# A change to a kernel

A Trainium2 kernel in raw Bass. Each change is traced through the code before it is run; then its result is given, and at the end why.

## The inputs

From the reference program:

~~~python
D_MODEL = 1024
BATCH = 1
SEQ = 512
DEPTH = 1
CHUNK = 64
GMLP_BLOCK = 128
GMLP_GROUPS = 8
GMLP_WIDTH = D_MODEL
GMLP_GROUP_WIDTH = GMLP_WIDTH // GMLP_GROUPS
HEAD_DIM = 64
N_HEADS = D_MODEL // HEAD_DIM
N_KV_HEADS = 4
WINDOW = 128
WINDOW_CHUNKS = WINDOW // CHUNK
ATTN_WIDTH = N_HEADS * HEAD_DIM
KV_WIDTH = N_KV_HEADS * HEAD_DIM
IN_SPLITS = (GMLP_WIDTH, GMLP_WIDTH, ATTN_WIDTH, KV_WIDTH, KV_WIDTH, D_MODEL, D_MODEL)
IN_WIDTH = sum(IN_SPLITS)
N_GROUPS = 4
EXPERTS_PER_GROUP = 8
N_EXPERTS = N_GROUPS * EXPERTS_PER_GROUP
TOP_K = 2
D_EXPERT = D_MODEL // 2
EPS = 1e-6
NEG_INF = -1e30
kernel_name = "hybrid_gmlp_swa_hmoe_block"
_drawn_inputs = setup_inputs
def setup_inputs(seed: int = 0) -> dict:
    key = jax.random.key(seed)
    ks = jax.random.split(key, 24)
    f32 = jnp.float32
    L = DEPTH
    def nrm(k, shape, scale):
        return jax.random.normal(k, shape, f32) * scale
    return {
        "x": nrm(ks[0], (BATCH, SEQ, D_MODEL), 1.0),
        "norm_mix_g": 1.0 + nrm(ks[1], (L, D_MODEL), 0.02),
        "w_in": nrm(ks[2], (L, D_MODEL, IN_WIDTH), D_MODEL ** -0.5),
        "gate_bias": nrm(ks[3], (L, 2 * D_MODEL), 0.1),
        "gmlp_ln_g": 1.0 + nrm(ks[4], (L, GMLP_WIDTH), 0.02),
        "gmlp_ln_b": nrm(ks[5], (L, GMLP_WIDTH), 0.02),
        "gmlp_w_s": nrm(ks[6], (L, GMLP_GROUPS, GMLP_BLOCK, GMLP_BLOCK), 0.5 * GMLP_BLOCK ** -0.5),
        "gmlp_b_s": 1.0 + nrm(ks[7], (L, GMLP_GROUPS, GMLP_BLOCK), 0.1),
        "attn_sinks": nrm(ks[8], (L, N_HEADS), 0.5),
        "w_branch_a": nrm(ks[9], (L, GMLP_WIDTH, D_MODEL), GMLP_WIDTH ** -0.5),
        "w_branch_b": nrm(ks[10], (L, ATTN_WIDTH, D_MODEL), ATTN_WIDTH ** -0.5),
        "w_out": nrm(ks[11], (L, D_MODEL, D_MODEL), D_MODEL ** -0.5),
        "norm_ffn_g": 1.0 + nrm(ks[12], (L, D_MODEL), 0.02),
        "w_router_group": nrm(ks[13], (L, D_MODEL, N_GROUPS), D_MODEL ** -0.5),
        "b_router_group": nrm(ks[14], (L, N_GROUPS), 0.01),
        "w_router_expert": nrm(ks[15], (L, D_MODEL, N_EXPERTS), D_MODEL ** -0.5),
        "b_router_expert": nrm(ks[16], (L, N_EXPERTS), 0.01),
        "w_gate": nrm(ks[17], (L, N_EXPERTS, D_MODEL, D_EXPERT), D_MODEL ** -0.5),
        "w_up": nrm(ks[18], (L, N_EXPERTS, D_MODEL, D_EXPERT), D_MODEL ** -0.5),
        "w_down": nrm(ks[19], (L, N_EXPERTS, D_EXPERT, D_MODEL), D_EXPERT ** -0.5),
        "norm_final_g": 1.0 + nrm(ks[20], (D_MODEL,), 0.02),
    }
def setup_inputs(seed=0):
    import zlib
    import numpy as np
    out = dict(_drawn_inputs(seed))
    spreads = {}
    factors = {'gmlp_ln_g': 3.913,
     'gmlp_ln_b': 4.912,
     'attn_sinks': 3.509,
     'b_router_group': 4.166,
     'b_router_expert': 3.314,
     'norm_final_g': 2.95}
    for name, (base, spread) in spreads.items():
        noise = np.random.default_rng([zlib.crc32(name.encode()), seed]).standard_normal(out[name].shape)
        drawn = base * np.exp(spread * noise) if base else spread * noise
        out[name] = __import__('jax').numpy.asarray(drawn.astype(out[name].dtype))
    for name, factor in factors.items():
        out[name] = (out[name] * factor).astype(out[name].dtype)
    return out
~~~

## The kernel

This version passes the check below. Parts that the changes do not touch are left out, as marked.

~~~python
from collections import namedtuple
from contextlib import ExitStack
import numpy as np
import concourse.bass as bass
from concourse import mybir
F32 = mybir.dt.float32
F32R = mybir.dt.float32r
BF16 = mybir.dt.bfloat16
I32 = mybir.dt.int32
ALU = mybir.AluOpType
ACT = mybir.ActivationFunctionType
AX = mybir.AxisListType
P = 128
# ... lines 14 to 17 left out
def build_block(nc, x, norm_mix_g, w_in, gate_bias, gmlp_ln_g, gmlp_ln_b, gmlp_w_s, gmlp_b_s,
# ... lines 19 to 21 left out
    _, SEQ, D = x.shape
    TT = SEQ // P
    KT = D // P
    GROUPS = gmlp_w_s.shape[1]
    H = attn_sinks.shape[1]
    KVW = (w_in.shape[2] - 5 * D) // 2
    HD = D // H
    KVH = KVW // HD
    REP = H // KVH
# ... lines 31 to 34 left out
    DE = w_gate.shape[3]
# ... lines 36 to 65 left out
    xnT_hi = at("xnT_hi", [P, KT, SEQ], F32R, 0)
    xnT_lo = at("xnT_lo", [P, KT, SEQ], F32R, 16)
    v_tok = at("v_tok", [P, TT, D], F32, 32)
# ... lines 69 to 75 left out
    ln_g = at("ln_g", [P, D], F32, 80)
    ln_b = at("ln_b", [P, D], F32, 84)
# ... lines 78 to 80 left out
    x_tok = at("x_tok", [P, TT, D], F32, 96)
    xn_tok = at("xn_tok", [P, TT, D], F32, 112)
# ... lines 83 to 86 left out
    raw = [at(f"raw{b}", [P, 2048], F32, 128 + 8 * b) for b in range(2)]
    whi = [at(f"whi{b}", [P, 2048], F32R, 144 + 8 * b) for b in range(2)]
# ... lines 89 to 99 left out
    ident = at("ident", [P, P], F32, 218)
    small = at("small", [P, 220], F32, 218.5)
# ... lines 102 to 110 left out
    y_hi = at("y_hi", [P, D], F32R, 136)
    y_lo = at("y_lo", [P, D], F32R, 140)
    h_tok = at("h_tok", [P, TT, D], F32, 176)
    ffn_g = at("ffn_g", [P, D], F32, 192)
# ... lines 115 to 128 left out
    final_g = at("final_g", [P, D], F32, 208)
    result = at("result", [P, TT, D], F32, 32)
    square_of = at("square_of", [P, 8, 512], F32, 0)
    taken = [0]
    def col(n):
        taken[0] += n
        assert taken[0] <= 220
        return small[:, taken[0] - n:taken[0]]
    mix_g, gate_b, ffn_gT, final_gT, sinks = col(KT), col(2 * KT), col(KT), col(KT), col(2 * REP)
    mean_sq, rstd, root_work = col(TT), col(TT), col(TT)
    ln_stats, ln_mv = col(TT * 12), col(TT * 2)
    neg_max, sink_e, denom = ([col(REP) for _ in range(2)] for _ in range(3))
    eps_col, x_root = col(1), col(TT)
    w_first, w_second, row_both = col(TT), col(TT), col(2 * TT)
    row_first, row_second = row_both[:, 0:TT], row_both[:, TT:2 * TT]
    row_weight = [col(1) for _ in range(2)]
# ... lines 145 to 162 left out
    earlier = at("earlier", [P, P], BF16, 199)
# ... lines 164 to 173 left out
    with ctx:
        bank = [ctx.enter_context(nc.psum_tensor(f"bank{i}", [P, 512], F32)) for i in range(8)]
        def sem(name):
            return ctx.enter_context(nc.semaphore(name))
        WIDE, TALL = 4, 8
        units = []
        def raw_view(c, kt):
            return raw[c % 2][:, :].rearrange("p (k n) -> p k n", k=kt)
        def add_unit(kt, moves):
            c = len(units)
            units.append([(dst(raw_view(c, kt)), src) for dst, src in moves])
        whole = lambda v: v
        for n in range(2):
            for kh in range(2):
                add_unit(WIDE, [(whole, w_in[0, kh * 512:(kh + 1) * 512, D + n * 512:D + (n + 1) * 512]
                                 .rearrange("(k p) n -> p k n", p=P))])
        for u in range(4):
            moves = []
            for m in range(2):
                for s in range(2):
                    head = 8 * (u // 2) + 4 * s + 2 * (u % 2) + m
                    moves.append((lambda v, m=m, s=s: v[:, :, m * P + s * HD:m * P + (s + 1) * HD],
                                  w_in[0, :, 2 * D + head * HD:2 * D + (head + 1) * HD]
# ... lines 197 to 200 left out
        tall(w_in[0], 3 * D)
        tall(w_in[0], 3 * D + KVW)
        for u in range(4):
            tall(w_in[0], u * 256)
        for u in range(4):
            tall(w_in[0], 3 * D + 2 * KVW + u * 256)
            tall(w_branch_a[0], u * 256)
        for u in range(4):
            tall(w_in[0], 4 * D + 2 * KVW + u * 256)
            by_head = w_branch_b[0].rearrange("(p s r q) n -> s q p r n", p=2, s=2, r=REP, q=HD)
            moves = []
            for s in range(2):
                for pp in range(2):
                    moves.append((lambda v, s=s, pp=pp: v[s * HD:(s + 1) * HD, pp * REP:(pp + 1) * REP, :],
                                  by_head[s, :, pp, :, u * 256:(u + 1) * 256]))
            add_unit(TALL, moves)
        for n in range(2):
            for kh in range(2):
                add_unit(WIDE, [(whole, w_out[0, kh * 512:(kh + 1) * 512, n * 512:(n + 1) * 512]
                                 .rearrange("(k p) n -> p k n", p=P))])
        ZV, Q, KVA, ZU, GA, GB, WO = 0, 4, 8, 10, 14, 22, 30
# ... lines 222 to 228 stand in the diff
        unit_loaded = [sem("unit_loaded0"), sem("unit_loaded1")]
        hi_split, lo_split = sem("hi_split"), sem("lo_split")
        half_used = sem("half_used")
# ... lines 232 to 238 stand in the diff
        wsT_psum, wsT_ready, ln_ready = sem("wsT_psum"), sem("wsT_ready"), sem("ln_ready")
        va_psum, va_ready, kT_cleared = sem("va_psum"), sem("va_ready"), sem("kT_cleared")
        sv_done, sp_ready = sem("sv_done"), sem("sp_ready")
        alibi_ready, scores_done, scores_read, negmax_ready = (
            sem(n) for n in ("alibi_ready", "scores_done", "scores_read", "negmax_ready"))
        exp_done, probs_ready, turned, probsT_ready = (
            sem(n) for n in ("exp_done", "probs_ready", "turned", "probsT_ready"))
        pv_done, att_ready, merged_ready, h_ready = (
            sem(n) for n in ("pv_done", "att_ready", "merged_ready", "h_ready"))
        dve_step = sem("dve_step")
        hsq_summed, hg_ready, hgT_psum, hgT_a, hgT_b, rstd_ready = (
            sem(n) for n in ("hsq_summed", "hg_ready", "hgT_psum", "hgT_a", "hgT_b", "rstd_ready"))
        hn_hi_ready, hn_lo_ready = sem("hn_hi_ready"), sem("hn_lo_ready")
        router_scaled, logits_done, hgT_c = sem("router_scaled"), sem("logits_done"), sem("hgT_c")
        logits_ready = sem("logits_ready")
        route_sub, route_exp, picked_ready, choices_spread, ranks_done, routed = (
            sem(n) for n in ("route_sub", "route_exp", "picked_ready", "choices_spread", "ranks_done", "routed"))
        slot_loaded = [sem(f"slot_loaded{s}") for s in range(4)]
        over_slot_loaded = [sem(f"over_slot_loaded{s}") for s in range(4)]
        over_pair_free = sem("over_pair_free")
# ... lines 259 to 261 left out
        main = Line(*(sem(name) for name in Line._fields))
        over = Line(*(sem("over_" + name) for name in Line._fields))
        ysq_summed, y_gained, out_stored = sem("ysq_summed"), sem("y_gained"), sem("out_stored")
        final_g_psum, final_g_ready = sem("final_g_psum"), sem("final_g_ready")
        y_mean_ready, y_root_ready = sem("y_mean_ready"), sem("y_root_ready")
        y_rstd_ready, last_spread = sem("y_rstd_ready"), sem("last_spread")
        result_low, result_high = sem("result_low"), sem("result_high")
        ranks_read, first_onehot, first_weights = sem("ranks_read"), sem("first_onehot"), sem("first_weights")
        ordered, spare_loaded = sem("ordered"), sem("spare_loaded")
        gate_half_done, up_half_done, down_half_done = (sem(f"{name}_half_done") for name in ("gate", "up", "down"))
        last_loaded = [sem(f"last_loaded{c}") for c in range(4)]
        def wait_unit_used(eng, c):
            if c < Q:
                if c % 2 == 0:
                    eng.wait_ge(half_used, c // 2 + 1)
# ... lines 277 to 285 left out
            elif c % 2 == 0:
                eng.wait_ge(half_used, 3 + (c - WO) // 2)
# ... lines 288 to 298 left out
        FINAL_TOKENS = ((0, 1), (1, 2), (2, 4))
# ... lines 300 to 312 left out
        def _(sp):
            def load_unit(c):
                if c >= 2:
                    sp.wait_ge(hi_split, c - 1)
                    sp.wait_ge(lo_split, c - 1)
                for dst, src in units[c]:
                    sp.dma_start(dst, src).then_inc(unit_loaded[c % 2], 16)
            def flat(w, e):
                return w[0, e].rearrange("(p c) n -> p (c n)", p=P)
            def load_half(k, s, w, e, half):
                part = slice(half * 4 * DE, (half + 1) * 4 * DE)
                sp.dma_start(R[2 * (k % 4) + s][:, part].rearrange("p (a n) -> p a n", a=1),
                             w[0, bass.ds(e, 1), :, :].rearrange("a (p c) n -> p a (c n)", p=P)[:, :, part]
                             ).then_inc(slot_loaded[k % 4], 16)
            def load_step(slot, w, e0, e1, loaded=slot_loaded):
                for s, e in enumerate((e0, e1)):
                    sp.dma_start(R[2 * slot + s][:, :].rearrange("p (a n) -> p a n", a=1),
# ... lines 330 to 338 stand in the diff
                             (ln_b[:, :], gmlp_ln_b[0].partition_broadcast(P)),
                             (gate_bs[:, :, :], gmlp_b_s[0].partition_broadcast(P)),
                             (sinks[0:HD, :].rearrange("q (p r) -> q p r", p=2), by_side[0].partition_broadcast(HD)),
                             (sinks[HD:P, :].rearrange("q (p r) -> q p r", p=2), by_side[1].partition_broadcast(HD))):
                sp.dma_start(dst, src).then_inc(consts_loaded, 16)
            for c in range(2, UNITS - 2):
                load_unit(c)
# ... lines 346 to 358 left out
            load_unit(UNITS - 2)
# ... lines 360 to 362 left out
            load_unit(UNITS - 1)
# ... lines 364 to 388 left out
            for i in range(1, ITERS):
# ... lines 390 to 398 left out
                for m, w in enumerate((w_gate, w_up, w_down)):
                    if i == 1 and m == 0:
                        continue
                    for a in range(n_e // 2):
                        k = step_at[i, m, a]
                        i4, m4, _ = steps[k - 4]
                        if k in PARTED:
# ... lines 406 to 424 left out
                            continue
                        sp.wait_ge(DONE[m4], i4 + 1)
                        if k < LAST_STEPS[0]:
                            load_step(k % 4, w, chosen[2 * a], chosen[2 * a + 1])
                            continue
                        if k == LAST_STEPS[0]:
                            continue
                        for part, (c0, c1, n0, n1) in enumerate(LAST_PARTS):
                            for s in range(4):
                                sp.dma_start(R[2 * (LAST_STEPS[s // 2] % 4) + s % 2][:, :]
# ... lines 435 to 437 left out
                                             ).then_inc(last_loaded[part], 16)
# ... lines 439 to 444 left out
        def _(pool):
            pool.memset(ident[:, :], 0.0).then_inc(ident_made, 1)
            pool.wait_ge(ident_made, 1)
            pool.affine_select(out=ident[:, :], in_=ident[:, :], compare_op=ALU.not_equal, fill=1.0, base=0,
# ... lines 449 to 465 left out
            pool.iota(turns[:, :, 0:4], pattern=[[4, RUNS], [1, 4]], base=HEAVY, channel_multiplier=0,
                      allow_small_or_imprecise_dtypes=True).then_inc(route_iotas_made, 1)
            pool.iota(turns[:, :, 4:], pattern=[[HEAVY_RUN, RUNS], [1, HEAVY_RUN]], base=0, channel_multiplier=0,
                      allow_small_or_imprecise_dtypes=True).then_inc(route_iotas_made, 1)
            pool.wait_ge(route_iotas_made, 9)
            pool.affine_select(out=earlier[:, :], in_=all_ones[:, :], compare_op=ALU.is_gt, fill=0.0, base=0,
# ... lines 472 to 486 stand in the diff
                return pe.matmul(dst, lo_w, hi_x, start=False, stop=stop)
            def wide_unit(c, kh, xT_hi, xT_lo, done, before_last=None):
                pe.wait_ge(lo_split, c + 1)
                w_h = whi[c % 2][:, :].rearrange("p (k n) -> p k n", k=WIDE)
                w_l = wlo[c % 2][:, :].rearrange("p (k n) -> p k n", k=WIDE)
                for t in range(TT):
# ... lines 493 to 496 left out
                    if c >= WO and kh == 0 and c >= WO + 2:
                        pe.wait_ge(h_ready, 2 * (c - WO) - 3 + t)
                    for k in range(WIDE):
                        kk = kh * WIDE + k
                        if c == WO and t == TT - 1 and k == 0:
                            pe.wait_ge(gate_used, 24)
# ... lines 503 to 509 stand in the diff
                        pe.matmul(dst, xT_hi[:, kk, ts], w_h[:, k, :], start=first, stop=False)
                        pe.matmul(dst, xT_hi[:, kk, ts], w_l[:, k, :], start=False, stop=False)
                        mm = pe.matmul(dst, xT_lo[:, kk, ts], w_h[:, k, :], start=False, stop=last)
                    if kh == 1:
                        mm.then_inc(done, 1)
                if kh == 0:
                    mm.then_inc(half_used, 1)
            def first_unit():
# ... lines 518 to 540 stand in the diff
                w_h = whi[c % 2][:, :].rearrange("p (k n) -> p k n", k=TALL)
                w_l = wlo[c % 2][:, :].rearrange("p (k n) -> p k n", k=TALL)
                ms = slice(m * P, (m + 1) * P)
                for k in range(KT):
                    mm = three(dst, w_h[:, k, ms], w_l[:, k, ms], xT_hi[:, k, :], xT_lo[:, k, :],
                               k == 0, k == KT - 1)
                mm.then_inc(done, 1)
            def act_tile(c, m, a):
                pe.wait_ge(act_tile_read, a - 1)
                tall_tile(c, m, bank[a % 2][:, :], xnT_hi, xnT_lo, act_tile_done)
            def attention_slot(s):
                if s < STEPS:
                    pair, n = step_of(s)
# ... lines 554 to 560 left out
                    for r in range(REP):
                        for side in range(2):
                            mm = pe.matmul(bank[3 + s % 2][side * HD:(side + 1) * HD, r * P + lo:(r + 1) * P],
                                           qT[:, pair * REP + r, n * HD:(n + 1) * HD],
                                           kT[side][:, pair, (n - 1) * HD + lo:(n + 1) * HD], start=True, stop=True)
                    mm.then_inc(scores_done, 1)
                if 3 <= s < STEPS + 3:
                    pair, n = step_of(s - 3)
                    pe.wait_ge(probsT_ready, s - 2)
                    pe.wait_ge(att_ready, s - 3)
                    keys = slice(0, P if n else HD)
                    values = va_odd[keys, n // 2 - 1, :] if n and n % 2 == 0 else va_even[keys, n // 2, :]
                    for side in range(2):
                        kv = 2 * pair + side
# ... lines 575 to 577 left out
                if 2 <= s < STEPS + 2:
                    _, n = step_of(s - 2)
                    keys = slice(0 if n else HD, P)
# ... lines 581 to 583 left out
                    for r in range(REP):
                        mm = pe.transpose(bank[5 + s % 2][0:P if n else HD, r * P:(r + 1) * P], probs[s % 2][:, r, keys], ident[:, :])
                    mm.then_inc(turned, 1)
            for c in range(ZV, Q):
                if c == ZV:
                    first_unit()
                    continue
                wide_unit(c, c % 2, xnT_hi, xnT_lo, act_tile_done)
                if c == 1:
                    pe.wait_ge(consts_loaded, 16 * 6)
                    for g in range(GROUPS):
                        mm = pe.transpose(bank[6 + g // 4][:, (g % 4) * P:(g % 4 + 1) * P], ws_nat[:, g, :], ident[:, :])
# ... lines 596 to 599 left out
            for c in range(ZU, GA):
                for m in range(2):
                    g = 2 * (c - ZU) + m
                    act_tile(c, m, 20 + g)
                    if g == 0:
                        pe.wait_ge(wsT_ready, 1)
                        pe.wait_ge(act_tile_read, 20)
                        for j in range(2):
                            for t in range(TT):
                                mm = pe.transpose(bank[6 + j][:, t * P:(t + 1) * P], vaT[:, j, t * P:(t + 1) * P], ident[:, :])
                        mm.then_inc(va_psum, 1)
                        for j in range(2):
                            for t in range(TT - 1):
                                mm = pe.transpose(bank[4 + j][:, t * P:(t + 1) * P],
                                                  vaT[:, j, t * P + HD:(t + 1) * P + HD], ident[:, :])
# ... lines 615 to 645 left out
            def turn_h(t):
# ... lines 647 to 650 left out
                for c in range(KT):
                    mm = pe.transpose(bank[4 + 2 * (t % 2) + c // 4][:, (c % 4) * P:(c % 4 + 1) * P],
                                      h_tok[:, t, c * P:(c + 1) * P], ident[:, :])
# ... lines 654 to 676 left out
            def keep_warm(n):
                for _ in range(n):
                    pe.matmul(bank[4][:, :], ident[:, :], h_tok[:, 0, 0:512], start=True, stop=True)
# ... lines 680 to 693 left out
            def gather_first():
                def add_part(part, t, c):
                    last = part is hn_lo and t == TT - 1
                    mm = pe.matmul(bank[PACK_BANKS[c // 2]][:, (c % 2) * 2 * P:(c % 2 + 1) * 2 * P],
                                   part[:, t, c, :], onehot[:, t, :], start=(part is hn_hi and t == 0 and c % 2 == 0),
# ... lines 699 to 719 left out
            def gather_rows(line, g):
                pe.wait_ge(line.onehot_ready, g)
                for c in range(KT):
                    for t in range(TT):
                        for part in (hn_hi, hn_lo):
                            mm = pe.matmul(bank[PACK_BANKS[c // 2]][:, (c % 2) * 2 * P:(c % 2 + 1) * 2 * P],
                                           part[:, t, c, :], onehot[:, t, :],
                                           start=(t == 0 and part is hn_hi), stop=(t == TT - 1 and part is hn_lo))
# ... lines 728 to 752 left out
            def turn_rows(line, i):
                pe.wait_ge(line.rows_ready, i + 1)
                for c in range(FT):
                    mm = pe.transpose(bank[4][:, c * P:(c + 1) * P], act_rows[:, c, :], ident[:, :])
                mm.then_inc(line.rows_turned, 1)
            def project_down(line, slots, i, added, half_done=None):
# ... lines 759 to 764 left out
                if half_done is not None:
                    pe.wait_ge(spare_loaded, 48)
                    for c in range(FT):
                        for n in range(2):
                            for s in range(n_e):
                                w_s = R[5][:, c * D:(c + 1) * D] if s else first_down[c // 2][:, c % 2 * D:(c % 2 + 1) * D]
# ... lines 771 to 778 left out
                for n, done in enumerate(dones):
                    if added is not None:
                        pe.wait_ge(line.h_added, added + n)
                    for c in range(FT):
                        for s in range(n_e):
                            mm = pe.matmul(bank[5 + n][s * w:(s + 1) * w, :], actT[:, c, s * w:(s + 1) * w],
                                           R[2 * slots[s // 2][0] + s % 2][:, c * D + n * 512:c * D + (n + 1) * 512],
                                           start=(c == 0), stop=(c == FT - 1))
                    mm.then_inc(done, 1)
            def project_last_down(slots, part):
                pe.wait_ge(last_loaded[part], 64)
                w = P // 4
                c0, c1, n0, n1 = LAST_PARTS[part]
                for c in range(c0, c1):
                    for n, done in ((0, main.y_left), (1, main.down_done))[n0:n1]:
                        for s in range(4):
                            mm = pe.matmul(bank[5 + n][s * w:(s + 1) * w, :], actT[:, c, s * w:(s + 1) * w],
                                           R[2 * slots[s // 2][0] + s % 2][:, c * D + n * 512:c * D + (n + 1) * 512],
# ... lines 797 to 810 left out
            def start_final(j):
                n, t, b = FINAL[j]
                pe.matmul(bank[b][:, :], ident[:, :], h_tok[:, t, n * 512:(n + 1) * 512], start=True, stop=False)
# ... lines 814 to 820 left out
            def fill(n, b=3):
                pe.matmul(bank[b][:, 0:n], ident[:, :], h_tok[:, 0, 0:n], start=True, stop=True)
# ... lines 823 to 876 left out
            for k in range(KT):
                mm = pe.matmul(bank[1 if k < 4 else 4][:, (k % 4) * P:(k % 4 + 1) * P],
                               final_gT[:, k:k + 1].to_broadcast([P, P]), ident[:, :], start=True, stop=True)
# ... lines 880 to 918 left out
        def _(act):
# ... lines 920 to 923 left out
            for dst, src in consts:
                act.dma_start(dst, src).then_inc(vecs_loaded, 16)
            def split_hi(c):
                act.wait_ge(unit_loaded[c % 2], landed[c])
                if c >= 2:
                    wait_unit_used(act, c - 2)
                act.activation(whi[c % 2][:, :], raw[c % 2][:, :], ACT.Copy).then_inc(hi_split, 1)
            def start_unit(c):
                if c + 1 < UNITS:
                    split_hi(c + 1)
# ... lines 934 to 938 left out
            def attention_slot(s):
                if 2 <= s < STEPS + 2:
                    _, n = step_of(s - 2)
                    keys = slice(0, P if n else HD)
# ... lines 943 to 945 left out
                    act.activation(probsT[s % 2][keys, :, :], bank[5 + s % 2][keys, :].rearrange("k (r q) -> k r q", r=REP),
                                   ACT.Copy).then_inc(probsT_ready, 1)
                if s < STEPS:
                    _, n = step_of(s)
                    act.wait_ge(negmax_ready, s + 1)
                    for r in range(REP):
                        row = probs[s % 2][:, r, 0 if n else HD:]
                        act.activation(row, row, ACT.Exp, bias=neg_max[s % 2][:, r:r + 1],
                                       accum_out=denom[s % 2][:, r:r + 1])
# ... lines 955 to 975 stand in the diff
                for t in range(TT if c % 2 else 0):
                    a = 4 * (c // 2) + t
                    act.wait_ge(act_tile_done, a + 1)
                    act.activation(v_tok[:, t, (c // 2) * 512:(c // 2 + 1) * 512], bank[t][:, :],
                                   ACT.Gelu).then_inc(act_tile_read, 1)
            for c in range(Q, ZU):
                start_unit(c)
                for m in range(2):
# ... lines 984 to 987 left out
                    if 8 <= j < 10:
                        act.activation(kT[0][0:HD, j - 8, :], bank[j % 2][0:HD, :], ACT.Copy)
                        act.activation(kT[1][HD:P, j - 8, :], bank[j % 2][HD:P, :], ACT.Copy).then_inc(act_tile_read, 1)
                    else:
                        dst = qT[:, j, :] if j < 8 else vaT[:, j - 10, :]
                        act.activation(dst, bank[j % 2][:, :], ACT.Copy).then_inc(act_tile_read, 1)
# ... lines 994 to 1000 left out
            for u in range(4):
                start_unit(GA + 2 * u)
                for m in range(2):
                    j = 2 * u + m
                    gate_tile(28 + j, ACT.Tanh, bias=gate_b[:, j:j + 1], scale=0.5)
# ... lines 1006 to 1009 left out
            for u in range(4):
                start_unit(GB + 2 * u)
                for m in range(2):
                    j = 2 * u + m
                    gate_tile(36 + j, ACT.Tanh, bias=gate_b[:, KT + j:KT + j + 1], scale=0.5)
# ... lines 1015 to 1017 left out
            def square_h(n, t):
# ... lines 1019 to 1021 left out
                act.activation(squares[:, :], h_tok[:, t, n * 512:(n + 1) * 512], ACT.Square, scale=float(D) ** -0.5,
                               accum_out=half_sq[:, TT * n + t:TT * n + t + 1]).then_inc(hsq_summed, 1)
            def copy_hgT(t, half):
                act.wait_ge(hgT_psum, t + 1)
                act.activation(hgT[t // 2][:, 4 * half:4 * half + 4, (t % 2) * P:(t % 2 + 1) * P],
                               bank[4 + 2 * (t % 2) + half][:, :].rearrange("p (c q) -> p c q", c=4),
                               ACT.Copy).then_inc(hgT_c if half else hgT_a, 1)
# ... lines 1029 to 1032 left out
            def scale_h(t):
                act.wait_ge(rstd_ready, t // 2 + 1)
                act.wait_ge(hg_ready, TT + t + 1)
                act.activation(hn_hi[:, t, :, :], hg[:, t, :, :], ACT.Copy, scale=rstd[:, t:t + 1]).then_inc(hn_hi_ready, 1)
# ... lines 1037 to 1051 left out
            def copy_pack(line, g):
                for c in (0, 4):
                    act.wait_ge(line.pack_done, 4 * g + c // 2 + 1)
                    act.activation(packT[:, c:c + 2, :], bank[PACK_BANKS[c // 2]][:, :].rearrange("p (c q) -> p c q", c=2),
                                   ACT.Copy).then_inc(line.pack_a, 1)
# ... lines 1057 to 1060 left out
            def copy_actT(line, i):
                act.wait_ge(line.rows_turned, i + 1)
                act.activation(actT[:, :, :], bank[4][:, :].rearrange("p (c q) -> p c q", c=FT),
                               ACT.Copy).then_inc(line.actT_ready, 1)
            def high_y(line, i, odd, n):
                act.wait_ge((line.y_left, line.down_done)[n], i + 1)
                act.activation(y_hi[:, n * 512:(n + 1) * 512], bank[5 + n][:, :], ACT.Copy,
                               scale=row_weight[odd]).then_inc(line.y_hi_ready, 1)
# ... lines 1069 to 1090 left out
            for n in range(2):
                act.activation(final_g[:, n * 512:(n + 1) * 512], bank[1 + 3 * n][:, :], ACT.Copy).then_inc(final_g_ready, 1)
            act.activation(x_root[:, 0:1], eps_col, ACT.Sqrt)
# ... lines 1094 to 1096 left out
            def square_y(j):
                n, t, b = FINAL[j]
                act.wait_ge(last_spread, j + 1)
                act.activation(square_of[:, j, :], bank[b][:, :], ACT.Square, scale=float(D) ** -0.5,
                               accum_out=half_sq[:, TT * n + t:TT * n + t + 1]).then_inc(ysq_summed, 1)
            def root_y(group):
                part = slice(*FINAL_TOKENS[group])
                act.wait_ge(y_mean_ready, group + 1)
                act.activation(x_root[:, part], mean_sq[:, part], ACT.Sqrt).then_inc(y_root_ready, 1)
            def scale_y(j):
                n, t, b = FINAL[j]
                half = result[:, t, n * 512:(n + 1) * 512]
                act.activation(half, half, ACT.Copy, scale=rstd[:, t:t + 1]).then_inc(result_high, 1)
# ... lines 1110 to 1128 left out
        def _(dve):
# ... lines 1130 to 1134 left out
            def inverse_root(y, value, biased=False):
# ... lines 1136 to 1138 left out
                for _ in range(3):
# ... lines 1140 to 1143 left out
            dve.memset(eps_col, EPS).then_inc(eps_made, 1)
            dve.memset(kT[0][HD:P, :, :], 0.0).then_inc(kT_cleared, 1)
            dve.memset(kT[1][0:HD, :, :], 0.0).then_inc(kT_cleared, 1)
            def split_lo(c):
                dve.wait_ge(hi_split, c + 1)
                dve.tensor_tensor(wlo[c % 2][:, :], raw[c % 2][:, :], whi[c % 2][:, :].bitcast(F32),
                                  ALU.subtract).then_inc(lo_split, 1)
            def start_unit(c):
                if c + 1 < UNITS:
                    split_lo(c + 1)
            def make_alibi():
# ... lines 1155 to 1159 left out
                for h in range(H):
                    pair, side, r = h // (2 * REP), h // REP % 2, h % REP
                    half = slice(side * HD, (side + 1) * HD)
                    last = dve.tensor_scalar(alibi[half, pair * REP + r, :], dist[half, :], -slopes[h], None, ALU.mult)
                last.then_inc(alibi_ready, 1)
                then(dve.tensor_scalar(gate_b, gate_b, 0.5, None, ALU.mult))
            def layernorm_stats():
# ... lines 1167 to 1174 left out
                then(dve.tensor_copy(mean_sq, ln_mv.rearrange("p (t s) -> p t s", s=2)[:, :, 1]))
                inverse_root(rstd, mean_sq)
            def layernorm(t):
                row = v_tok[:, t, :]
                then(dve.tensor_scalar(row, row, ln_mv[:, 2 * t:2 * t + 1], rstd[:, t:t + 1], ALU.subtract, ALU.mult))
                then(dve.tensor_tensor(row, row, ln_g[:, :], ALU.mult))
                dve.tensor_tensor(row, row, ln_b[:, :], ALU.add).then_inc(ln_ready, 1)
            def attention_slot(s):
                if 1 <= s < STEPS + 1:
                    _, n = step_of(s - 1)
# ... lines 1185 to 1192 left out
                if s < STEPS:
                    pair, n = step_of(s)
# ... lines 1195 to 1200 left out
                    dve.scalar_tensor_tensor(
                        out=probs[s % 2][:, :, lo:], in0=bank[3 + s % 2][:, :].rearrange("q (r k) -> q r k", r=REP)[:, :, lo:],
                        scalar=SCALE, in1=alibi[:, pair * REP:(pair + 1) * REP, lo:], op0=ALU.mult,
                        op1=ALU.add).then_inc(scores_read, 1)
                    dve.wait_ge(scores_read, s + 1)
                    sink = sinks[:, REP * pair:REP * (pair + 1)]
                    then(dve.tensor_reduce(neg_max[s % 2], probs[s % 2][:, :, lo:], AX.X, ALU.max))
                    then(dve.tensor_tensor(neg_max[s % 2], neg_max[s % 2], sink, ALU.max))
                    then(dve.tensor_scalar(neg_max[s % 2], neg_max[s % 2], -1.0, None, ALU.mult))
                    dve.tensor_tensor(sink_e[s % 2], sink, neg_max[s % 2], ALU.add).then_inc(negmax_ready, 1)
                if 3 <= s < STEPS + 3:
                    pair, n = step_of(s - 3)
                    dve.wait_ge(pv_done, s - 2)
                    src = bank[7][:, 0:REP * HD].rearrange("p (r q) -> p r q", q=HD)
                    hi = attT_hi[:, pair * REP:(pair + 1) * REP, n * HD:(n + 1) * HD]
# ... lines 1216 to 1250 stand in the diff
                else:
                    start_unit(c)
                if c == 1:
                    dve.wait_ge(wsT_psum, 1)
                    for g4 in range(2):
                        last = dve.tensor_copy(wsT[:, 4 * g4:4 * g4 + 4, :],
                                               bank[6 + g4][:, :].rearrange("p (g i) -> p g i", g=4))
# ... lines 1258 to 1265 left out
            for c in range(ZU, GA):
                for m in range(2):
# ... lines 1268 to 1290 left out
                    dve.tensor_tensor(spT_lo[:, g, :], gated[:, :], spT_hi[:, g, :].bitcast(F32),
                                      ALU.subtract).then_inc(sp_ready, 1)
# ... lines 1293 to 1308 left out
            for u in range(4):
                start_unit(GB + 2 * u)
                start_unit(GB + 2 * u + 1)
                for m in range(2):
# ... lines 1313 to 1321 left out
                    dve.scalar_tensor_tensor(out=mgT_lo[:, j, :], in0=merged[:, :], scalar=0.5,
                                             in1=mgT_hi[:, j, :].bitcast(F32), op0=ALU.mult,
                                             op1=ALU.subtract).then_inc(merged_ready, 1)
            def add_h(n, t):
                dve.wait_ge(dve_tile_done, 16 + 4 * n + t + 1)
                part = h_tok[:, t, n * 512:(n + 1) * 512]
                dve.tensor_tensor(part, bank[t][:, :], part, ALU.add).then_inc(h_ready, 1)
            def gain_h(n, t):
                half = slice(n * 512, (n + 1) * 512)
# ... lines 1331 to 1344 left out
            dve.wait_ge(lo_split, UNITS)
# ... lines 1346 to 1350 left out
            def norm_h(pair):
                part = slice(2 * pair, 2 * pair + 2)
                dve.wait_ge(hsq_summed, TT + 2 * pair + 2)
                then(dve.tensor_tensor(mean_sq[:, part], half_sq[:, part],
                                       half_sq[:, TT + 2 * pair:TT + 2 * pair + 2], ALU.add))
                inverse_root(rstd[:, part], mean_sq[:, part])
# ... lines 1357 to 1370 left out
            def low_h(t):
                dve.wait_ge(hn_hi_ready, t + 1)
                dve.scalar_tensor_tensor(out=hn_lo[:, t, :, :], in0=hg[:, t, :, :], scalar=rstd[:, t:t + 1],
                                         in1=hn_hi[:, t, :, :].bitcast(F32), op0=ALU.mult,
                                         op1=ALU.subtract).then_inc(hn_lo_ready, 1)
# ... lines 1376 to 1399 left out
            dve.tensor_tensor(gexp[:, :, :], glog, wide_t(gmax, NG), ALU.subtract).then_inc(route_sub, 1)
# ... lines 1401 to 1412 left out
            dve.tensor_tensor(gap, v2, v1, ALU.subtract).then_inc(route_sub, 1)
# ... lines 1414 to 1427 left out
            def pick_rows_of(values, t0, t1):
                then(dve.tensor_tensor(cand[:, :, t0:t1, :], sel[:, :, t0:t1, :],
                                       values[:, t0:t1, :].unsqueeze(1).to_broadcast([P, 2, t1 - t0, NE]), ALU.mult))
                then(dve.tensor_reduce(rows_of[:, :, t0:t1], cand[:, :, t0:t1, :], AX.X, ALU.add))
# ... lines 1432 to 1557 left out
            def low_y(line, i, odd, halves=(0, 1)):
                dve.wait_ge(line.row_weight_ready, i + 1)
                for n in halves:
                    dve.wait_ge(line.y_hi_ready, 2 * i + n + 1)
                    dve.scalar_tensor_tensor(out=y_lo[:, n * 512:(n + 1) * 512], in0=bank[5 + n][:, :], scalar=row_weight[odd],
                                             in1=y_hi[:, n * 512:(n + 1) * 512].bitcast(F32), op0=ALU.mult,
                                             op1=ALU.subtract).then_inc(line.y_lo_ready, 1)
            def add_rows(line, i):
                for n in range(2):
                    for t in range(TT):
                        dve.wait_ge(line.spread_done, 8 * i + TT * n + t + 1)
                        part = h_tok[:, t, n * 512:(n + 1) * 512]
                        dve.tensor_tensor(part, bank[SPREAD_BANKS[n][t]][:, :], part, ALU.add).then_inc(line.h_added, 1)
# ... lines 1571 to 1624 left out
            def final_mean(group):
                t0, t1 = FINAL_TOKENS[group]
                part = slice(t0, t1)
                dve.wait_ge(ysq_summed, 4 + t1)
# ... lines 1629 to 1631 left out
            def final_rstd(group):
                part = slice(*FINAL_TOKENS[group])
                y, value, work = rstd[:, part], mean_sq[:, part], root_work[:, part]
                dve.wait_ge(y_root_ready, group + 1)
# ... lines 1636 to 1639 left out
                dve.wait_ge(y_rstd_ready, group + 1)
# ... lines 1641 to 1665 left out
def kernel(**inputs):
# ... lines 1667 to 1670 left out
    for name in _INS:
        a = np.ascontiguousarray(inputs[name])
        arrays[name] = a
        args.append(nc.dram_tensor(name, a.shape, mybir.dt.from_np(a.dtype), kind="ExternalInput").ap())
    shape = arrays["x"].shape
    args.append(nc.dram_tensor("out", shape, F32, kind="ExternalOutput").ap())
# ... lines 1677 to 1679 left out
~~~

## The check

Each version is built for the chip and then run in the instruction-level simulator with its race detector on. The run must end, and the outputs must be finite and agree with the reference within bounds. A version can fail by a data race, a semaphore race, a deadlock, NaN or inf, wrong values, a read of memory that it has not written, or a refusal by the build. The simulator fills memory that was never written with NaN and refuses most reads of bytes that still belong to an earlier tile. The race detector takes semaphore waits and drains, with what follows from them, as order. Queue order serves between TensorE's matmuls and transposes, except in the row-tile case below; on another engine it does not order a compute instruction's write after an earlier compute instruction's read, whatever the distance. It also counts as data races, when nothing orders them, two engines on one PSUM bank and 32-partition quadrant, reads included; two matmuls from different row tiles of one tiling mode into one bank and quadrant; and two Pool instructions in which different Q7 cores both read or both write the same 16 partitions, the cores being counted from each operand's start partition. A wait on an engine's compute instruction covers its earlier compute instructions. Most reads of SBUF or PSUM bytes last written under another tensor's name are refused, padding included.

## Change 1, to the kernel above

~~~diff
--- before.py
+++ after.py
@@ -222,7 +222,7 @@
         UNITS = len(units)
         landed = []
         for c in range(UNITS):
-            landed.append((landed[c - 2] if c >= 2 else 0) + 16 * len(units[c]))
+            landed.append((landed[c - 2] if c >= 2 else 0) + (16 * len(units[c]) if c else 0))
         x_loaded, x_reloaded = [sem(f"x_loaded{t}") for t in range(TT)], sem("x_reloaded")
         vecs_loaded = sem("vecs_loaded")
         consts_loaded, late_loaded = sem("consts_loaded"), sem("late_loaded")
@@ -232,7 +232,9 @@
         ident_made, iota_made, route_iotas_made = sem("ident_made"), sem("iota_made"), sem("route_iotas_made")
         vecs_psum = sem("vecs_psum")
         square_summed, vecs_ready = sem("square_summed"), sem("vecs_ready")
-        eps_made, x_root_ready, x_normed, first_lo = (sem(n) for n in ("eps_made", "x_root_ready", "x_normed", "first_lo"))
+        eps_made, x_root_ready, x_normed = (sem(n) for n in ("eps_made", "x_root_ready", "x_normed"))
+        first_loaded = [sem(f"first_loaded{k}") for k in range(4)]
+        first_hi, first_lo = sem("first_hi"), sem("first_lo")
         xnT_psum, xhi_ready, xnT_ready = (sem(n) for n in ("xnT_psum", "xhi_ready", "xnT_ready"))
         act_tile_done, act_tile_read = sem("act_tile_done"), sem("act_tile_read")
         dve_tile_done, gate_used = sem("dve_tile_done"), sem("gate_used")
@@ -330,9 +332,14 @@
                                  w[0, bass.ds(e, 1), :, :].rearrange("a (p c) n -> p a (c n)", p=P)
                                  ).then_inc(loaded[slot], 16)
             by_side = attn_sinks[0].rearrange("(p s r) -> s p r", p=2, s=2)
-            for t in range(TT):
+            def load_x(t):
                 sp.dma_start(x_tok[:, t, :], x[0, t * P:(t + 1) * P, :]).then_inc(x_loaded[t], 16)
-            load_unit(0)
+            load_x(0)
+            load_x(1)
+            for k in range(WIDE):
+                sp.dma_start(raw[0][:, k * 512:(k + 1) * 512], w_in[0, k * P:(k + 1) * P, D:D + 512]).then_inc(first_loaded[k], 16)
+            load_x(2)
+            load_x(3)
             load_unit(1)
             for dst, src in ((ws_nat[:, :, :], gmlp_w_s[0].rearrange("g i j -> i g j")),
                              (ln_g[:, :], gmlp_ln_g[0].partition_broadcast(P)),
@@ -472,15 +479,25 @@
                                pattern=[[1, P]], channel_multiplier=-1).then_inc(route_iotas_made, 1)
         @block.tensor
         def _(pe):
+            def idle_products(n):
+                for _ in range(n):
+                    pe.matmul(bank[3][:, 0:P], ident[:, :], ident[:, :], start=True, stop=True)
+            def turn_x(pair):
+                for t in (2 * pair, 2 * pair + 1):
+                    pe.wait_ge(x_normed, t + 1)
+                    for k in range(WIDE):
+                        at_col = k % 2 * 2 * P + t % 2 * P
+                        mm = pe.transpose(bank[4 + 2 * pair + k // 2][:, at_col:at_col + P], xn_tok[:, t, k * P:(k + 1) * P], ident[:, :])
+                        if t % 2:
+                            mm.then_inc(xnT_psum, 1)
+                    if pair == 0:
+                        idle_products(4 - t)
             pe.wait_ge(ident_made, 2)
+            idle_products(14)
             pe.wait_ge(vecs_loaded, 16 * 4)
             pe.transpose(bank[0][:, 0:5 * KT], vec_rows[:, :], ident[0:5 * KT, 0:5 * KT]).then_inc(vecs_psum, 1)
-            for t in range(TT):
-                pe.wait_ge(x_normed, t + 1)
-                for k in range(WIDE):
-                    mm = pe.transpose(bank[4 + k][:, t * P:(t + 1) * P], xn_tok[:, t, k * P:(k + 1) * P], ident[:, :])
-                    if t == TT - 1:
-                        mm.then_inc(xnT_psum, 1)
+            idle_products(2)
+            turn_x(0)
             def three(dst, hi_w, lo_w, hi_x, lo_x, start, stop):
                 pe.matmul(dst, hi_w, hi_x, start=start, stop=False)
                 pe.matmul(dst, hi_w, lo_x, start=False, stop=False)
@@ -503,7 +520,7 @@
                         if c == WO + 1 and t == k == 0:
                             pe.wait_ge(merged_ready, KT)
                         if c == 1 and t == 0:
-                            pe.wait_ge(xnT_ready, kk + 1)
+                            pe.wait_ge(xnT_ready, WIDE + kk + 1)
                         ts = slice(t * P, (t + 1) * P)
                         dst = bank[t][:, :]
                         first, last = (kh == 0 and k == 0), (kh == 1 and k == WIDE - 1)
@@ -518,23 +535,28 @@
                 w_h = whi[0][:, :].rearrange("p (k n) -> p k n", k=WIDE)
                 w_l = wlo[0][:, :].rearrange("p (k n) -> p k n", k=WIDE)
                 pe.wait_ge(vecs_ready, 1)
-                for k in range(WIDE):
-                    pe.wait_ge(xnT_ready, k + 1)
-                    if k < WIDE - 1:
-                        pe.wait_ge(first_lo, k + 1)
-                    else:
-                        pe.wait_ge(lo_split, 1)
-                    for t in range(TT):
-                        ts = slice(t * P, (t + 1) * P)
-                        pe.matmul(bank[t][:, :], xnT_hi[:, k, ts], w_h[:, k, :], start=(k == 0), stop=False)
-                        pe.matmul(bank[t][:, :], xnT_hi[:, k, ts], w_l[:, k, :], start=False, stop=False)
-                        mm = pe.matmul(bank[t][:, :], xnT_lo[:, k, ts], w_h[:, k, :], start=False, stop=False)
-                    if k == WIDE - 1:
-                        mm.then_inc(half_used, 1)
-                    for t in range(TT):
-                        mm = pe.transpose(bank[4 + k][:, t * P:(t + 1) * P], xn_tok[:, t, (WIDE + k) * P:(WIDE + k + 1) * P],
-                                          ident[:, :])
-                    mm.then_inc(xnT_psum, 1)
+                for pair in range(2):
+                    if pair == 1:
+                        turn_x(1)
+                    for k in range(WIDE):
+                        pe.wait_ge(xnT_ready, WIDE * pair + k + 1)
+                        if k < WIDE - 1:
+                            pe.wait_ge(first_lo, k + 1)
+                        else:
+                            pe.wait_ge(lo_split, 1)
+                        for t in (2 * pair, 2 * pair + 1):
+                            ts = slice(t * P, (t + 1) * P)
+                            pe.matmul(bank[t][:, :], xnT_hi[:, k, ts], w_h[:, k, :], start=(k == 0), stop=False)
+                            pe.matmul(bank[t][:, :], xnT_hi[:, k, ts], w_l[:, k, :], start=False, stop=False)
+                            mm = pe.matmul(bank[t][:, :], xnT_lo[:, k, ts], w_h[:, k, :], start=False, stop=False)
+                        if pair == 0:
+                            continue
+                        if k == WIDE - 1:
+                            mm.then_inc(half_used, 1)
+                        for t in range(TT):
+                            mm = pe.transpose(bank[4 + k][:, t * P:(t + 1) * P], xn_tok[:, t, (WIDE + k) * P:(WIDE + k + 1) * P],
+                                              ident[:, :])
+                        mm.then_inc(xnT_psum, 1)
             def tall_tile(c, m, dst, xT_hi, xT_lo, done):
                 if m == 0:
                     pe.wait_ge(lo_split, c + 1)
@@ -955,21 +977,41 @@
                     act.activation(sink_e[s % 2], sink_e[s % 2], ACT.Exp).then_inc(exp_done, 1)
             act.wait_ge(eps_made, 1)
             act.activation(x_root[:, 0:1], eps_col, ACT.Sqrt)
-            for t in range(TT):
+            def square_x(t):
                 act.wait_ge(x_loaded[t], 16)
                 act.activation(xn_tok[:, t, :], x_tok[:, t, :], ACT.Square, scale=float(D) ** -0.5,
                                accum_out=mean_sq[:, t:t + 1]).then_inc(square_summed, 1)
-                if t % 2:
-                    act.wait_ge(square_summed, t + 1)
-                    act.activation(x_root[:, t - 1:t + 1], mean_sq[:, t - 1:t + 1], ACT.Sqrt,
-                                   bias=eps_col).then_inc(x_root_ready, 1)
-            split_hi(0)
+            def root_x(t0, t1):
+                act.wait_ge(square_summed, t1)
+                act.activation(x_root[:, t0:t1], mean_sq[:, t0:t1], ACT.Sqrt, bias=eps_col).then_inc(x_root_ready, 1)
+            def first_high(k):
+                cols = slice(k * 512, (k + 1) * 512)
+                act.wait_ge(first_loaded[k], 16)
+                act.activation(whi[0][:, cols], raw[0][:, cols], ACT.Copy).then_inc(first_hi if k < WIDE - 1 else hi_split, 1)
+            def high_x(pair, k):
+                act.wait_ge(xnT_psum, WIDE * pair + 2 * (k // 2) + 2)
+                act.activation(xnT_hi[:, k, pair * 2 * P:(pair + 1) * 2 * P],
+                               bank[4 + 2 * pair + k // 2][:, k % 2 * 2 * P:(k % 2 + 1) * 2 * P], ACT.Copy,
+                               scale=mix_g[:, k:k + 1]).then_inc(xhi_ready, 1)
+            for t in range(2):
+                square_x(t)
+                root_x(t, t + 1)
+            for k in range(WIDE):
+                first_high(k)
             act.wait_ge(vecs_ready, 1)
-            for k in range(KT):
-                act.wait_ge(xnT_psum, k + 1)
-                act.activation(xnT_hi[:, k, :], bank[4 + k % 4][:, :], ACT.Copy, scale=mix_g[:, k:k + 1]).then_inc(xhi_ready, 1)
-                if k == WIDE - 1:
-                    split_hi(1)
+            high_x(0, 0)
+            high_x(0, 1)
+            square_x(2)
+            high_x(0, 2)
+            high_x(0, 3)
+            square_x(3)
+            root_x(2, 4)
+            split_hi(1)
+            for k in range(WIDE):
+                high_x(1, k)
+            for k in range(WIDE, KT):
+                act.wait_ge(xnT_psum, WIDE + k + 1)
+                act.activation(xnT_hi[:, k, :], bank[k][:, :], ACT.Copy, scale=mix_g[:, k:k + 1]).then_inc(xhi_ready, 1)
             for c in range(ZV, Q):
                 if c != ZV:
                     start_unit(c)
@@ -1216,35 +1258,49 @@
                     lo = attT_lo[:, pair * REP:(pair + 1) * REP, n * HD:(n + 1) * HD]
                     then(dve.tensor_copy(hi, src))
                     dve.tensor_tensor(lo, src, hi.bitcast(F32), ALU.subtract).then_inc(att_ready, 1)
-            dve.wait_ge(vecs_loaded, 16 * 4)
-            dve.wait_ge(vecs_psum, 1)
-            dve.tensor_copy(small[:, 0:5 * KT], bank[0][:, 0:5 * KT]).then_inc(vecs_ready, 1)
-            dve.wait_ge(vecs_ready, 1)
-            for pair in range(2):
-                part = slice(2 * pair, 2 * pair + 2)
+            def norm_x(group, t0, t1):
+                part = slice(t0, t1)
                 y, value, work = rstd[:, part], mean_sq[:, part], root_work[:, part]
-                dve.wait_ge(x_root_ready, pair + 1)
+                dve.wait_ge(x_root_ready, group + 1)
                 dve.tensor_scalar(value, value, EPS, None, ALU.add)
                 then(dve.reciprocal(y, x_root[:, part]))
                 then(dve.tensor_tensor(work, y, value, ALU.mult))
                 then(dve.scalar_tensor_tensor(out=work, in0=work, scalar=-0.5, in1=y, op0=ALU.mult, op1=ALU.mult))
                 then(dve.scalar_tensor_tensor(out=y, in0=work, scalar=1.5, in1=y, op0=ALU.add, op1=ALU.mult))
-                for t in range(2 * pair, 2 * pair + 2):
+                for t in range(t0, t1):
                     dve.tensor_scalar(xn_tok[:, t, :], x_tok[:, t, :], rstd[:, t:t + 1], None, ALU.mult).then_inc(x_normed, 1)
             def first_low(k):
                 cols = slice(k * 512, (k + 1) * 512)
-                dve.wait_ge(hi_split, 1)
+                if k < WIDE - 1:
+                    dve.wait_ge(first_hi, k + 1)
+                else:
+                    dve.wait_ge(hi_split, 1)
                 dve.tensor_tensor(wlo[0][:, cols], raw[0][:, cols], whi[0][:, cols].bitcast(F32),
                                   ALU.subtract).then_inc(first_lo if k < WIDE - 1 else lo_split, 1)
-            for k in range(KT):
-                if k < WIDE:
-                    first_low(k)
-                dve.wait_ge(xhi_ready, k + 1)
-                dve.scalar_tensor_tensor(out=xnT_lo[:, k, :], in0=bank[4 + k % 4][:, :], scalar=mix_g[:, k:k + 1],
+            def low_x(pair, k):
+                dve.wait_ge(xhi_ready, WIDE * pair + k + 1)
+                ts = slice(pair * 2 * P, (pair + 1) * 2 * P)
+                dve.scalar_tensor_tensor(out=xnT_lo[:, k, ts], in0=bank[4 + 2 * pair + k // 2][:, k % 2 * 2 * P:(k % 2 + 1) * 2 * P],
+                                         scalar=mix_g[:, k:k + 1], in1=xnT_hi[:, k, ts].bitcast(F32), op0=ALU.mult,
+                                         op1=ALU.subtract).then_inc(xnT_ready, 1)
+            norm_x(0, 0, 1)
+            dve.wait_ge(vecs_loaded, 16 * 4)
+            dve.wait_ge(vecs_psum, 1)
+            dve.tensor_copy(small[:, 0:5 * KT], bank[0][:, 0:5 * KT]).then_inc(vecs_ready, 1)
+            dve.wait_ge(vecs_ready, 1)
+            norm_x(1, 1, 2)
+            for k in range(WIDE):
+                first_low(k)
+                low_x(0, k)
+            norm_x(2, 2, 4)
+            for k in range(WIDE):
+                low_x(1, k)
+            split_lo(1)
+            for k in range(WIDE, KT):
+                dve.wait_ge(xhi_ready, WIDE + k + 1)
+                dve.scalar_tensor_tensor(out=xnT_lo[:, k, :], in0=bank[k][:, :], scalar=mix_g[:, k:k + 1],
                                          in1=xnT_hi[:, k, :].bitcast(F32), op0=ALU.mult,
                                          op1=ALU.subtract).then_inc(xnT_ready, 1)
-                if k == WIDE - 1:
-                    split_lo(1)
             for c in range(ZV, Q):
                 if c == ZV:
                     make_alibi()
~~~

### Trace

1. The hunks in order.
 - `landed`: unit 0 now adds 0.
 - Semaphores: `first_loaded[0..3]` and `first_hi` are new.
 - SP: x tiles 0 and 1, four 512-column pieces of unit 0 into `raw[0]`, x tiles 2 and 3, then unit 1.
 - PE start: idle products into bank 3. `turn_x(pair)` packs two k blocks per bank, in banks 4 and 5 (pair 0) and 6 and 7 (pair 1).
 - `wide_unit`, c == 1: the wait on `xnT_ready` becomes `WIDE + kk + 1`.
 - `first_unit`: two passes, tokens 0-1 and then tokens 2-3.
 - ACT: `square_x`, `root_x`, `first_high`, `high_x`, in a new order.
 - DVE: `norm_x` in three groups, `first_low`, `low_x`, in a new order.

2. `landed`. landed = [0, 16·len1, 16·len2, ...]. Unit 0 no longer increments `unit_loaded[0]`, and `split_hi(0)` is gone, so unit 2 is the first on that semaphore and starts from 0. The arithmetic agrees. `load_unit(2)` waits `hi_split` ≥ 1 and `lo_split` ≥ 1. These come from `first_high(3)` and `first_low(3)`, and a wait on a compute instruction covers earlier compute instructions of the same engine, so all four pieces of `raw[0]` are read before the reload.

3. Do the pieces hold the right rows? Piece k puts `w_in[0, k*P:(k+1)*P, D:D+512]` at columns k·512. The old load used `(k p) n -> p k n` for n = 0, kh = 0, which is the same layout. Each piece has its own semaphore, waited to 16 by `first_high(k)`. This closes.

4. x statistics. `root_x(0,1)` waits `square_summed` ≥ 1, `root_x(1,2)` waits 2, `root_x(2,4)` waits 4. `x_root_ready` goes 1, 2, 3, and `norm_x` groups 0, 1, 2 wait for 1, 2, 3. `norm_x` adds EPS into `mean_sq` only after ACT has read that column. `norm_x(0)` now runs before the copy into `small[:, 0:40]`, but `mean_sq`, `rstd`, `root_work` and `x_root` lie beyond column 40. No overlap.

5. Idle products. They read `ident` after `ident_made` ≥ 2 and write bank 3, columns 0:128, with `start=True`. Bank 3 is next written by `first_unit`, t = 3, k = 0, also with `start=True`, on the same PE queue. No printed reader of bank 3 comes earlier. Closed.

6. `turn_x(0)`. t = 0 writes k = 0, 1 to bank 4 at columns 0 and 256, and k = 2, 3 to bank 5, without increments. t = 1 writes columns 128 and 384 and increments `xnT_psum` to 1, 2, 3, 4. `high_x(0, k)` waits 2·(k//2)+2: values 2, 2, 4, 4. So ACT starts on bank 4 only after both of its blocks are complete. PE against ACT is ordered there, and for pair 1 the waits are 6, 6, 8, 8 against counts 5..8.

7. PE reuse of the banks in pair 1. At k = 0, PE waits `xnT_ready` ≥ 5 and then transposes into bank 4, whose readers `low_x(0,0..1)` gave counts 1 and 2. At k = 2 it waits 7 and writes bank 6, whose readers gave 5 and 6. At k = 3 it waits 8 and writes bank 7, whose readers gave 7 and 8. The counts on `xnT_psum` then run 9..12, matching `WIDE + k + 1` for k = 4..7, and `xnT_ready` reaches 12 for the waits in unit 1. This part holds.

8. Could the new order deadlock? PE pair 0 needs `xnT_ready` 1..4 and `lo_split` 1. ACT reaches `first_high` 0..3 and `high_x(0, *)` using only loads, `eps_made`, its own `square_summed`, `vecs_ready` and `xnT_psum` ≤ 4. DVE reaches `vecs_ready` after `norm_x(0)` and `vecs_psum`, which PE gives before `turn_x(0)`. For pair 1, ACT issues `root_x(2,4)` after `high_x(0,3)`, DVE runs `norm_x(2)` after `low_x(0,3)`, and PE then gets `x_normed` 3 and 4. No cycle.

9. ACT against DVE on the packed banks. Formerly block k had bank `4 + k % 4` to itself; now blocks 0 and 1 share bank 4. Does anything order ACT's read of one block against DVE's read of the other? ACT issues `high_x(0,0)`, reading `bank[4][:, 0:256]` and incrementing `xhi_ready` to 1, then at once `high_x(0,1)`, reading `bank[4][:, 256:512]`; its only wait is `xnT_psum` ≥ 2, already met. DVE's `low_x(0,0)` waits `dve.wait_ge(xhi_ready, WIDE * pair + k + 1)`, that is 1, and reads `bank[4][:, 0:256]`.

10. Other orders that might cover that pair: before `low_x(0,0)`, DVE waits for `x_root_ready` ≤ 2, `vecs_ready` and `first_hi` 1, all given before `high_x(0,1)` or by other work. In the other direction, `high_x(0,1)` waits on nothing that DVE signals after `low_x(0,0)`; `xnT_psum` 2 comes from PE, which depends on `x_normed` 2, earlier still. So `high_x(0,1)` and `low_x(0,0)` are unordered, on all 128 partitions of bank 4.

11. Disjoint columns do not help. The Trainium skill's PSUM page says two engines on the same bank and quadrant collide, reads against reads included and disjoint columns too, and the check counts the pair as a race. It recurs on bank 5 (`high_x(0,3)` with `low_x(0,2)`) and, in pair 1, on bank 6 (`high_x(1,1)` with `low_x(1,0)`) and bank 7. In timing, ACT goes straight on to `high_x(0,1)` as DVE is released by `high_x(0,0)`, so actual overlap is likely too.

12. Later blocks k = 4..7 use `bank[k]`, one block per bank, with DVE behind `xhi_ready` 9..12; no sharing there.

13. Weighing: loads, counts, bank reuse by PE and progress all close. The unordered ACT and DVE reads within banks 4 to 7 rest wholly on printed lines and need no special schedule to be unordered. The forecast is a data race, as a PSUM bank conflict, first at `high_x(0,1)` against `low_x(0,0)`.

Verdict before the run: it fails with a data race (chance of passing: 7 in 100).

### Result

The version failed with a data race.

~~~text
PsumBankConflict: PSUM bank conflict (core 0): DVE READ(bank4) and the earlier Activation READ(bank4) both use PSUM bank 4, partitions 0-31, and nothing orders them: the earlier instruction is Activation instruction #15 and engine DVE is only synchronized with Activation instructions through #14.
Prior Instruction I-5873 : ACT Activation wait:S[xnT_psum]>=2 out=[dt.float32r@xnT_hi_49_set+512:[[4096, 128], [1, 256]]] in=[dt.float32@bank4_set+256:[[512, 128], [1, 256]], 0, dt.float32@small_91_set+1:[[220, 128], [1, 1]], 0] func=ActivationFunctionType.Copy  update:S[xhi_ready]++1
Current Instruction I-6574 : DVE TensorScalarPtr wait:S[xhi_ready]>=1 out=[dt.float32r@xnT_lo_50_set:[[4096, 128], [1, 256]]] in=[dt.float32@bank4_set:[[512, 128], [1, 256]], dt.float32@small_91_set:[[220, 128], [1, 1]], dt.float32@xnT_hi_49_set:[[4096, 128], [1, 256]]] op0=AluOpType.mult reverse0=False op1=AluOpType.subtract reverse1=False apply_transpose=False is_tensor_scalar_addr=False is_scalar_tensor_tensor=True is_tensor_tensor_scan=False negate_second_output=False  update:S[xnT_ready]++1
~~~

## Trying a fix

Step 9 found this: the message's Activation #15 is `high_x(0, 1)` on `bank4`+256, and DVE, synchronized through #14, is `low_x(0, 0)`. Each `low_x` must wait for both `high_x` of its bank; one count in `low_x` also mends banks 5 to 7.

~~~diff
--- before.py
+++ after.py
@@ -1279,5 +1279,5 @@
                                   ALU.subtract).then_inc(first_lo if k < WIDE - 1 else lo_split, 1)
             def low_x(pair, k):
-                dve.wait_ge(xhi_ready, WIDE * pair + k + 1)
+                dve.wait_ge(xhi_ready, WIDE * pair + 2 * (k // 2) + 2)
                 ts = slice(pair * 2 * P, (pair + 1) * 2 * P)
                 dve.scalar_tensor_tensor(out=xnT_lo[:, k, ts], in0=bank[4 + 2 * pair + k // 2][:, k % 2 * 2 * P:(k % 2 + 1) * 2 * P],
~~~

The waits become 2, 2, 4, 4 and 6, 6, 8, 8, so DVE enters each packed bank after ACT's last read of it. No `high_x` depends on a `low_x` of its own pair, and pair 1 needs only counts that pair 0 reaches, so no cycle appears. PE's reuse at `xnT_ready` 5 to 8 still follows both readers. What remains is a second fault behind the first, or a left-out wait that rests on the old counts. Chance of passing: 88 in 100.

The patched version passed the check.

The run confirms one changed count on the simulator; the patched version was not run on a chip. It cures the fault and keeps the packing; the overlap that it rules out, of ACT's second read of a bank with DVE's first, is the collision itself. "must wait" is too strong: odd `high_x` could wait on `xnT_ready`. "only counts that pair 0 reaches" is false: pair 1 waits for `xnT_psum` 6 and 8. "last read" holds for packed blocks; k ≥ 4 reads banks 4 to 7 again.

## Why change 1 failed

The rule is in the stated check and on the Trainium skill's PSUM page: two engines on one bank and quadrant collide, reads included and disjoint columns too. Before the change, blocks k and k + 4 used `bank[4 + k % 4]` in turn, with PE's wait on `xnT_ready` between them, so a wait for the block's own `xhi_ready` count was enough.

On a chip, overlapping reads raise `PSUM_COLLISION` and can return wrong data; the overlap itself is not run.

The trace in hindsight. Steps 9 to 11 decided it, and their finding holds; step 9's "to itself" is false of the old code, where blocks k and k + 4 took one bank in turn. Recounted for the patched version: `high_x` still waits 2, 2, 4, 4 for pair 0 and 6, 6, 8, 8 for pair 1; `low_x` now waits for the same values on `xhi_ready`. The later blocks see 9 to 12 on `xnT_psum`, and `xnT_ready` reaches 12. The repeats on banks 5 to 7 follow from the same lines, but the failing run stops at the first pair, so none was shown alone. The failing run did not test step 8's finding of no cycle; the patched version ran to its end with the same order of work and later waits in `low_x`. Step 5 rests on printed readers of bank 3, and the passing run reported no conflict there.

To carry over. When a change packs several blocks into one PSUM bank and 32-partition quadrant that two engines access in turn, check that the first engine's access to the next block is ordered against the second engine's access to the previous one, in either direction, by a wait or a chain of waits; disjoint columns do not separate them.
